# A change to a kernel

A Trainium2 kernel in raw Bass. Each change is traced through the code before it is run; then its result is given, and at the end why.

## The inputs

From the reference program:

~~~python
D_MODEL = 1024
BATCH = 1
SEQ = 128
DEPTH = 1
DEC_BATCH = 1
DEC_SEQ = 1024
PAST_LEN = 128
GRID_W = 64
N_HEADS = 16
HEAD_DIM = 64
D_RWKV = N_HEADS * HEAD_DIM
D_CONV = D_MODEL
CONV_W = 3
D_DECAY_LORA = 64
D_AAA_LORA = 64
D_GATE_LORA = 128
D_FF = 4 * D_MODEL
N_BRANCH = 2
D_IN_PROJ = 3 * D_RWKV + 2 * D_DECAY_LORA + 2 * D_AAA_LORA + D_GATE_LORA + 3 * D_CONV + N_BRANCH * D_MODEL
EPS = 1e-6
LNX_EPS = 64e-5
kernel_name = 'bidir_rwkv7_shortconv_flow_step'
_drawn_inputs = setup_inputs
def setup_inputs(seed: int = 0) -> dict:
    key = jax.random.key(seed)
    ks = jax.random.split(key, 32)
    def nrm(i, shape, scale):
        return scale * jax.random.normal(ks[i], shape, dtype=jnp.float32)
    st_shape = (DEC_BATCH, DEPTH, N_HEADS, HEAD_DIM, HEAD_DIM)
    return {
        'x_prompt': nrm(0, (BATCH, SEQ, D_MODEL), 1.0),
        'x_sample': nrm(1, (DEC_BATCH, DEC_SEQ, D_MODEL), 1.0),
        'state_rwkv_fwd': nrm(2, st_shape, 0.5),
        'state_rwkv_bwd': nrm(3, st_shape, 0.5),
        'c': nrm(4, (DEC_BATCH, D_MODEL), 1.0),
        'c_ctx': nrm(5, (D_MODEL,), 1.0),
        'norm1_g': 1.0 + nrm(6, (DEPTH, D_MODEL), 0.05),
        'norm2_g': 1.0 + nrm(7, (DEPTH, D_MODEL), 0.05),
        'w_ada': nrm(8, (DEPTH, D_MODEL, 6 * D_MODEL), 0.5 * D_MODEL ** -0.5),
        'b_ada': nrm(9, (DEPTH, 6 * D_MODEL), 0.02),
        'w_in': nrm(10, (DEPTH, D_MODEL, D_IN_PROJ), D_MODEL ** -0.5),
        'w0': -1.0 + nrm(11, (DEPTH, 2, D_RWKV), 0.3),
        'w2': nrm(12, (DEPTH, 2, D_DECAY_LORA, D_RWKV), 0.1),
        'a0': nrm(13, (DEPTH, 2, D_RWKV), 0.1),
        'a2': nrm(14, (DEPTH, 2, D_AAA_LORA, D_RWKV), 0.5 * D_AAA_LORA ** -0.5),
        'g2': nrm(15, (DEPTH, D_GATE_LORA, D_RWKV), D_GATE_LORA ** -0.5),
        'k_k': 0.85 + nrm(16, (DEPTH, D_RWKV), 0.05),
        'k_a': 1.0 + nrm(17, (DEPTH, D_RWKV), 0.05),
        'r_k': nrm(18, (DEPTH, N_HEADS, HEAD_DIM), 0.1),
        'lnx_w': 1.0 + nrm(19, (DEPTH, D_RWKV), 0.05),
        'lnx_b': nrm(20, (DEPTH, D_RWKV), 0.02),
        'conv_w': nrm(21, (DEPTH, CONV_W, D_CONV), CONV_W ** -0.5),
        'w_pa': nrm(22, (DEPTH, D_RWKV, D_MODEL), D_RWKV ** -0.5),
        'w_pb': nrm(23, (DEPTH, D_CONV, D_MODEL), D_CONV ** -0.5),
        'w_o': nrm(24, (DEPTH, D_MODEL, D_MODEL), D_MODEL ** -0.5),
        'w_ff1': nrm(25, (DEPTH, D_MODEL, D_FF), D_MODEL ** -0.5),
        'w_ff2': nrm(26, (DEPTH, D_FF, D_MODEL), D_FF ** -0.5),
        'final_norm_g': 1.0 + nrm(27, (D_MODEL,), 0.05),
    }
def setup_inputs(seed=0):
    import zlib
    import numpy as np
    out = dict(_drawn_inputs(seed))
    spreads = {}
    factors = {'state_rwkv_fwd': 8.0,
     'state_rwkv_bwd': 8.0,
     'k_k': 22.925,
     'lnx_w': 8.0,
     'lnx_b': 42.744,
     'norm2_g': 3.048}
    for name, (base, spread) in spreads.items():
        noise = np.random.default_rng([zlib.crc32(name.encode()), seed]).standard_normal(out[name].shape)
        drawn = base * np.exp(spread * noise) if base else spread * noise
        out[name] = __import__('jax').numpy.asarray(drawn.astype(out[name].dtype))
    for name, factor in factors.items():
        out[name] = (out[name] * factor).astype(out[name].dtype)
    return out
~~~

## The kernel

This version passes the check below. Parts that the changes do not touch are left out, as marked.

~~~python
from contextlib import ExitStack
import concourse.bass as bass
# ... lines 3 to 8 stand in the diff
D = 1024
KT = D // P
LAT, CTX = 1024, 128
T = LAT + CTX
G = 3
GN = T // G
C = 128
NC_LAT = LAT // C
NC = T // C
# ... lines 18 to 24 stand in the diff
RING = 4
LEVELS = 6
EPS = 1e-6
LNX_EPS = 64e-5
DECAY = 0.6065306597126334
N_ADA_FIRST = 16
N_PRO = N_ADA_FIRST + 3
PAIR_BLOCKS = 12
N_PAIR0 = N_PRO
# ... lines 34 to 40 stand in the diff
PL_G2, PL_W, PL_B, PL = 0, 128, 129, 130
K_ID, K_BO, K_ONE, K_OFF, K_TRI, K_M1, K_GM, K_ALL = [P * n for n in (0, 1, 2, 3, 9, 15, 16, 20)]
TURN = [("r", "A"), ("k", "A"), ("v", "A"), ("w0", "A"), ("a0", "A"), ("w1", "A"), ("a1", "A"), ("ks", "D"),
        ("bon", "A"), ("vt", "D"), ("za", "A"), ("mu", "D"), ("zb", "A"), ("var", "A"), ("g2", "D"),
        ("cc", "A"), ("ch", "D"), ("cb", "D")]
BEHIND = ("bon", "vt", "mu", "var", "g2")
FIRST = [g for g in TURN if g[0] not in BEHIND]
LAST = [g for g in TURN if g[0] in BEHIND]
STREAM = ["r", "k", "v", "za", "zb", "cc", "ch", "cb"]
class Turn:
    def __init__(self, groups, turns, i=0):
        self.groups = [n for n, _ in groups]
        self.eng = dict(groups)
        per = {e: G * sum(1 for _, x in TURN if x == e) for e in "AD"}
        first = {e: G * sum(1 for _, x in FIRST if x == e) for e in "AD"}
        self.full0 = (G * len(FIRST) if turns else 0) + G * len(TURN) * i
        self.ev0 = {e: (first[e] if turns else 0) + per[e] * i for e in "AD"}
    def full(self, name, cg):
        return self.full0 + (G * self.groups.index(name) + cg + 1)
    def emptied(self, name, cg=G - 1):
        e = self.eng[name]
        before = self.groups[:self.groups.index(name)]
        return e, self.ev0[e] + (G * sum(1 for n in before if self.eng[n] == e) + cg + 1)
# ... lines 64 to 72 left out
class Chain:
    def __init__(self, eng, sem):
        self.eng, self.sem, self.n, self.base, self.per = eng, sem, 0, 0, 0
    def step(self, ins):
        ins.then_inc(self.sem, 1)
        self.n += 1
    def settle(self):
        self.eng.wait_ge(self.sem, self.base + self.n)
    def enter(self, it, per):
        self.start, self.per = self.n, per
        self.base = it * per
    def leave(self, times):
        assert self.n - self.start == self.per, (self.n - self.start, self.per)
        self.n = self.start + times * self.per
        self.base = 0
def flow_step(nc, xs, xp, wblocks, pack, packl, vecs, csil_in, consts, gfin, y_out, yp_out, st_out):
    ctx = ExitStack()
    with ctx:
        def sem(name):
            return ctx.enter_context(nc.semaphore(name))
        def scratch(name, n=KT):
            return nc.dram_tensor(name, [n, P, T], F32, kind="Internal").ap()
        xt_d, xa_d, xb_d, ga_d, gb_d = (scratch(n) for n in ("xt_d", "xa_d", "xb_d", "ga_d", "gb_d"))
        banks = [ctx.enter_context(nc.psum_tensor(f"bank{i}", [P, 512], F32)) for i in range(8)]
        def sb(st, name, shape, dt=F32):
            return st.enter_context(nc.sbuf_tensor(name, shape, dt))
        ring = [sb(ctx, f"ring{s}", [P, KT, P]) for s in range(RING)]
        ident = sb(ctx, "ident", [P, P])
        bones = sb(ctx, "bones", [P, P])
        ones = sb(ctx, "ones", [P, P])
        mods = sb(ctx, "mods", [P, 48, 2])
# ... lines 104 to 107 left out
        mul2 = sb(ctx, "mul2", [P, KT, 2])
# ... lines 109 to 127 left out
        pro.close()
        pw = ExitStack()
# ... lines 130 to 132 left out
        rt, kt, kk, kds, yf = (sb(pw, n, [P, T]) for n in ("rt", "kt", "kk", "kds", "yf"))
# ... lines 134 to 140 left out
        cct, cv = (sb(pw, n, [P, T]) for n in ("cct", "cv"))
# ... lines 142 to 146 left out
        tmpst = ExitStack()
        thw = [sb(tmpst, f"thw{d}", [P, T]) for d in range(2)]
        tha = [sb(tmpst, f"tha{d}", [P, T]) for d in range(2)]
        cum, en, tmp, gat = (sb(tmpst, n, [P, T]) for n in ("cum", "en", "tmp", "gat"))
        tmpst.close()
        gmat = [[[sb(pw, f"gmat{q}{d}{h}", [P, 4, P]) for h in range(2)] for d in range(2)] for q in range(2)]
        ltc = [[sb(pw, f"ltc{q}{h}", [P, P]) for h in range(2)] for q in range(2)]
        xt = [[sb(pw, f"xt{q}{h}", [P, P]) for h in range(2)] for q in range(2)]
        tc, xtb, p1 = ([sb(pw, f"{n}{h}", [P, P]) for h in range(2)] for n in ("tc", "xtb", "p1"))
        tt = [[sb(pw, f"tt{q}{d}", [P, 2, P]) for d in range(2)] for q in range(2)]
# ... lines 157 to 176 stand in the diff
        names = """x_in cst_in mask_in pro_full pro_act pro_dve xt_out0 xt_out1 cst_ok ss_ok rs_a1 xnrm_ok csil_a csil_ok ada1_full
# ... lines 178 to 191 stand in the diff
            a, b = cg * GN, (cg + 1) * GN
            return [(a, min(b, LAT), 0)] + ([(LAT, b, 1)] if b > LAT else [])
        def cols(cg):
            return slice(cg * GN, (cg + 1) * GN)
        def diag(x):
            return x.rearrange("p h v -> p (h v)").rearrange("p (x v) -> p x v", v=HD)[:, 0::3, :]
# ... lines 198 to 201 left out
        def _(sp):
            def load(b, slot):
                sp.dma_start(ring[slot][:], wblocks[b]).then_inc(w_full[slot], 16)
            for dst, k in ((ident, K_ID), (bones, K_BO), (ones, K_ONE)):
                sp.dma_start(dst[:], consts[:, k:k + P]).then_inc(S["cst_in"], 16)
            sp.dma_start(csil[:], csil_in).then_inc(S["cst_in"], 16)
            sp.dma_start(vec[:], vecs).then_inc(S["cst_in"], 16)
            for i in range(NC_LAT):
                sp.dma_start(x0[:, i, :], xs[i * P:(i + 1) * P, :]).then_inc(S["x_in"], 16)
            sp.dma_start(x0[:, NC_LAT, :], xp).then_inc(S["x_in"], 16)
            for b in range(RING):
                load(b, b)
            sp.dma_start(cst[:], consts[:, K_OFF:]).then_inc(S["mask_in"], 16)
            for b in range(RING, N_PRO + RING):
                if b - RING < N_ADA_FIRST:
                    sp.wait_ge(S["ada1_full"], b - RING + 1)
                else:
                    sp.wait_ge(S["pro_full"], 2 * G * KT + G * (b - RING - N_ADA_FIRST + 1))
                load(b, b % RING)
            def turn(tu, p, behind):
                if behind is not None:
                    sp.wait_ge(S["s0_ok"], 2 * p)
                sp.dma_start(pk[:], pack[p]).then_inc(S["pk_in"], 16)
                if behind is not None:
                    sp.wait_ge(ev["D"], tu.ev0["D"])
                    sp.dma_start(pl[:], packl[behind]).then_inc(S["pl_in"], 16)
                for k in range(RING, PAIR_BLOCKS + RING):
                    name = STREAM[k - RING] if k - RING < len(STREAM) else None
                    if name:
                        sp.wait_ge(S["pj_full"], tu.full(name, G - 1))
                    else:
                        sp.wait_ge(S["ada_full"], 4 * p + (k - RING - len(STREAM) + 1))
                    load(PAIR_BLOCKS * p + (N_PAIR0 + k), (N_PAIR0 + k) % RING)
                    if name in ("za", "zb", "cb"):
                        e, n = tu.emptied(name)
                        dst, src, out = {"za": (ga_d, gat, "ga_out"), "zb": (gb_d, gat, "ga_out"), "cb": (xb_d, cv, "xb_out")}[name]
                        sp.wait_ge(ev[e], n)
                        sp.dma_start(dst[p], src[:]).then_inc(S[out], 16)
                    if name == "v" and behind is not None:
                        spill_states(behind)
                    if name == "zb" and behind is not None:
                        spill_branch(tu, behind)
            def spill_states(p):
                sp.wait_ge(S["sf_ok"], 4 * p + 4)
                for d in range(2):
                    sp.dma_start(st_out[d, p], sfin[:, d, :]).then_inc(S["sf_out"], 16)
            def spill_branch(tu, p):
                sp.wait_ge(ev["D"], tu.emptied("g2")[1])
                sp.dma_start(xa_d[p], yf[:]).then_inc(S["xa_out"], 16)
            turn(Turn(FIRST, False), 0, None)
            with sp.Fori(0, PAIRS - 1) as i:
                turn(Turn(TURN, True, i), i + 1, i)
            last = Turn(LAST, True, PAIRS - 1)
            sp.wait_ge(ev["D"], last.ev0["D"])
# ... lines 256 to 265 stand in the diff
            for c in range(KT):
                pool.wait_ge(S["pro_act"], G * (c + 1))
                pool.dma_start(xt_d[c], xt_s[:, c % 2, :]).then_inc(S[f"xt_out{c % 2}"], 16)
            pool.wait_ge(S["pro_full"], 2 * G * KT)
            def first_inverse(p, j, h):
                q = j % 2
                pool.wait_ge(S["gram_ok"], 4 * NC * p + (4 * j + 2 * h + 2))
                ch.step(nc.gpsimd.tensor_tensor(ltc[q][h][:], gmat[q][0][h][:, 0, :], gmat[q][1][h][:, 0, :], ALU.add))
                ch.settle()
                ch.step(nc.gpsimd.tensor_tensor(xt[q][h][:], ltc[q][h][:], m1c[:], ALU.mult))
                ch.settle()
                nc.gpsimd.tensor_tensor(xt[q][h][:], xt[q][h][:], ident[:], ALU.add).then_inc(S["xt0_ok"], 1)
# ... lines 278 to 297 left out
            with pool.Fori(0, PAIRS - 1) as i:
                ch.enter(i, POOL_PAIR)
                pair_scan(i)
            ch.leave(PAIRS - 1)
            pair_scan(PAIRS - 1)
            for name, n in (("xa_out", PAIRS), ("xb_out", PAIRS), ("ga_out", 2 * PAIRS), ("sf_out", 2 * PAIRS), ("xt_out0", KT // 2), ("xt_out1", KT // 2)):
                pool.wait_ge(S[name], 16 * n)
# ... lines 305 to 322 stand in the diff
                pool.dma_start(dst, yo[:, i * D:(i + 1) * D]).then_inc(S["fin_out"], 16)
            pool.wait_ge(S["fin_out"], 16 * NC)
        @block.tensor
        def _(pe):
            def mm(out, lhsT, rhs, start, stop):
                return nc.tensor.matmul(out, lhsT, rhs, start=start, stop=stop)
            def weights(b, it=0, per=0):
                pe.wait_ge(w_full[b % RING], it * (16 * per // RING) + 16 * (b // RING + 1))
                return ring[b % RING]
            pe.wait_ge(S["cst_in"], 5 * 16)
            pe.wait_ge(S["x_in"], 16 * NC)
            for c in range(KT):
                for cg in range(G):
                    n = G * c + cg
                    if n >= WAVE:
                        pe.wait_ge(S["pro_act"], n - WAVE + 1)
                    for i in range(G):
                        ins = nc.tensor.transpose(banks[n % WAVE][:, i * P:(i + 1) * P], x0[:, cg * G + i, c * P:(c + 1) * P], ident[:])
                    ins.then_inc(S["pro_full"], 1)
            pe.wait_ge(S["csil_ok"], 1)
            for b in range(N_ADA_FIRST):
                w = weights(b)
                for k in range(KT):
                    ins = mm(banks[6][:, 2 * b:2 * b + 2], w[:, k, :], csil[:, k, :], k == 0, k == KT - 1)
                ins.then_inc(S["ada1_full"], 1)
            pe.wait_ge(S["xnrm_ok"], 1)
            for c in range(KT):
                for cg in range(G):
                    n = G * (KT + c) + cg
                    if n - WAVE < G * KT:
                        pe.wait_ge(S["pro_act"], n - WAVE + 1)
                    else:
                        pe.wait_ge(S["pro_dve"], n - WAVE - G * KT + 1)
# ... lines 356 to 359 left out
            for b in range(3):
                w = weights(N_ADA_FIRST + b)
                for cg in range(G):
                    n = G * (2 * KT + b) + cg
                    if n - WAVE >= 2 * G * KT:
                        pe.wait_ge(S["pro_act"], n - WAVE - G * KT + 1)
# ... lines 366 to 394 left out
            def single(tu, name, lhsT, rhs):
                for cg in range(G):
                    e, n = tu.freed(name, cg)
                    pe.wait_ge(ev[e], n)
                    mm(banks[cg][:, :GN], lhsT, rhs[:, cols(cg)], True, True).then_inc(S["pj_full"], 1)
# ... lines 400 to 437 left out
            def scan(p, filler):
# ... lines 439 to 442 left out
                def serial_ur(j, d):
# ... lines 444 to 452 left out
                    mm(o, gmat[q][d][1][:, 2, :], vp[:, c, 1, :], False, True).then_inc(S["ur_full"], 1)
                def serial_u(j, d):
# ... lines 455 to 459 left out
                    mm(o, tt[q][d][:, 1, :], urp[d][:, 1, :], False, True).then_inc(S["u_full"], 1)
# ... lines 461 to 475 left out
                def gram(j, h, d):
# ... lines 477 to 485 left out
                    mm(banks[3][:, 2 * P:4 * P], bkp[d][h][:, C:2 * C], rhs, True, True).then_inc(S["gram_full"], 1)
# ... lines 487 to 492 left out
                def invert(j, lev, h, part):
# ... lines 494 to 501 left out
                    elif part == "left":
                        pe.wait_ge(S["tc_ok"], n)
                        mm(o, ltc[q][h][:], tc[h][:], True, True).then_inc(S["p1_full"], 1)
                    else:
                        pe.wait_ge(S["p1_ok"], n)
                        pe.wait_ge(S["xtb_ok"], n)
                        mm(o, p1[h][:], xtb[h][:], True, True).then_inc(S["dt_full"], 1)
# ... lines 509 to 552 left out
            with pe.Fori(0, PAIRS - 1) as i:
# ... lines 554 to 557 left out
            last = Turn(LAST, True, PAIRS - 1)
            begin(PAIRS - 1)
            scan(PAIRS - 1, none())
            prepare(last, None, PAIRS - 1)
            pe.wait_ge(S["ab_in"], 16 * 2 * KT)
            def wave(n0, it, per_it, b, per_b, src):
                w = weights(b, it, per_b)
                for cg in range(G):
                    n = n0 + cg
                    pe.wait_ge(S["o_free"], it * per_it + n + 1)
                    for k in range(KT):
                        ins = mm(banks[n % WAVE][:, :GN], w[:, k, :], src[:, k, cols(cg)], k == 0, k == KT - 1)
                    ins.then_inc(S["o_full"], 1)
            with pe.Fori(0, KT // 2) as i:
# ... lines 572 to 581 stand in the diff
                pe.wait_ge(S["sq_ok"], m + 1)
                for cg in range(G):
# ... lines 584 to 596 stand in the diff
                for c in range(KT):
                    ins = nc.tensor.transpose(banks[2 * (t % 3) + c // 4][:, (c % 4) * P:(c % 4 + 1) * P], x2[:, c, t * P:(t + 1) * P], ident[:])
                ins.then_inc(S["fin_full"], 1)
        @block.scalar
        def _(act):
            A = nc.scalar.activation
            ch = Chain(act, S["act_chain"])
            act.wait_ge(S["cst_in"], 5 * 16)
            A(cth[:], csil[:], ACT.Tanh, scale=0.5).then_inc(S["csil_a"], 1)
            act.wait_ge(S["x_in"], 16 * NC)
            for i in range(NC):
                A(xnrm[:, i, :], x0[:, i, :], ACT.Square, accum_out=ss1[:, i:i + 1]).then_inc(S["ss_ok"], 1)
            act.wait_ge(S["ss_ok"], NC)
            act.wait_ge(S["cst_ok"], 1)
            A(rs1[:], ss1[:], ACT.Sqrt, scale=1.0 / D, bias=eps_t[:, 0:1]).then_inc(S["rs_a1"], 1)
            for c in range(KT):
                if c >= 2:
                    act.wait_ge(S[f"xt_out{c % 2}"], 16 * (c // 2))
                for cg in range(G):
                    n = G * c + cg
                    act.wait_ge(S["pro_full"], n + 1)
                    A(xt_s[:, c % 2, cols(cg)], banks[n % WAVE][:, :GN], ACT.Copy).then_inc(S["pro_act"], 1)
            for b, (dst, f, sc) in enumerate(((wl, ACT.Tanh, 1.0), (al, ACT.Copy, 1.0), (gl, ACT.Tanh, 0.5))):
                for cg in range(G):
                    n = G * (2 * KT + b) + cg
                    act.wait_ge(S["pro_full"], n + 1)
                    A(dst[:, cols(cg)], banks[n % WAVE][:, :GN], f, scale=sc).then_inc(S["pro_act"], 1)
            def empty(tu, name, out, func, **kw):
                for cg in range(G):
                    act.wait_ge(S["pj_full"], tu.full(name, cg))
                    A(out(cg), banks[cg][:, :GN], func, **kw).then_inc(ev["A"], 1)
            def prepare(tu, it, behind):
                if it is not None:
# ... lines 630 to 633 left out
                    act.wait_ge(ev["D"], tu.emptied("ks")[1])
                    A(en[:], en[:], ACT.Sqrt).then_inc(S["nrms_ok"], 1)
# ... lines 636 to 651 left out
                if it is not None:
                    if behind is not None:
                        act.wait_ge(ev["D"], tu.emptied("g2")[1])
# ... lines 655 to 657 left out
            def decays(it, d):
                act.wait_ge(S["lw_ok"], 2 * it + d + 1)
                A(en[:], cum[:], ACT.Exp, scale=-1.0).then_inc(S["exp_ok"], 1)
                act.wait_ge(S["exp_ok"], 8 * it + (4 * d + 1))
                A(cum[:], cum[:], ACT.Exp).then_inc(S["exp_ok"], 1)
                A(thw[d][:], thw[d][:], ACT.Exp).then_inc(S["exp_ok"], 1)
                A(emid[d][:], mid[d][:], ACT.Exp).then_inc(S["exp_ok"], 1)
            def scan(p, tu):
                def at(j, d):
                    return 2 * NC * p + (2 * j + d + 1)
                def pads(j):
                    for h in range(2):
                        hs = slice(h * HD, (h + 1) * HD)
                        for d in range(2):
                            if j:
                                act.wait_ge(S["gram_full"], 4 * NC * p + (4 * (j - 1) + 2 * h + d + 1))
                            A(bkp[d][h][hs, :], bk[d][hs, chunk(d, j), :, :].rearrange("p x t -> p (x t)"), ACT.Copy).then_inc(S["pad_ok"], 1)
                def to_diag(dst, j, d, full, col, ok):
                    act.wait_ge(S[full], at(j, d))
                    A(diag(dst[d][:]), heads(banks[6 + d][:, col:col + P]), ACT.Copy).then_inc(S[ok], 1)
                def outputs(j, d):
# ... lines 679 to 682 left out
                    A((yf, yb)[d][:, c * C:(c + 1) * C], banks[6 + d][:, 3 * P:4 * P], ACT.Copy).then_inc(S["y_ok"], 1)
# ... lines 684 to 691 left out
                def tokens(j):
                    act.wait_ge(S["tok_full"], NC * p + j + 1)
                    A(tok[j % 2][:].rearrange("p d x c -> p (d x c)"), banks[3][:, :], ACT.Copy).then_inc(S["tok_ok"], 1)
                def projected(j):
# ... lines 696 to 698 left out
                    dst = vn[:, cg * G:(cg + 1) * G, :].rearrange("p t v -> p (t v)") if name == "v" else (rt if name == "r" else kt)[:, cols(cg)]
                    act.wait_ge(S["pj_full"], tu.full(name, cg))
                    A(dst, banks[cg][:, :GN], ACT.Copy).then_inc(ev["A"], 1)
# ... lines 702 to 716 left out
            empty(first, "r", lambda cg: rt[:, cols(cg)], ACT.Copy)
            empty(first, "k", lambda cg: kt[:, cols(cg)], ACT.Copy)
            act.wait_ge(S["zero_ok"], 1)
            empty(first, "v", lambda cg: vn[:, cg * G:(cg + 1) * G, :].rearrange("p t v -> p (t v)"), ACT.Copy)
            prepare(first, 0, None)
            with act.Fori(0, PAIRS - 1) as i:
                tu = Turn(TURN, True, i)
                act.wait_ge(S["s0_ok"], 2 * i + 2)
                scan(i, tu)
                prepare(tu, i + 1, i)
# ... lines 727 to 746 stand in the diff
                    A(squares[:, (2 * t + i) * 512:(2 * t + i + 1) * 512], banks[2 * (t % 3) + i][:, :], ACT.Square, accum_out=fss[:, t, i:i + 1]).then_inc(S["fin_sq"], 1)
                act.wait_ge(S["fin_sum"], t + 1)
                A(frs[:, t:t + 1], fss[:, t, 0:1], ACT.Sqrt, scale=1.0 / D, bias=eps_t[:, 0:1]).then_inc(S["fin_std"], 1)
        @block.vector
        def _(dve):
            V = nc.vector
            ch = Chain(dve, S["dve_chain"])
            mul, add, sub = ALU.mult, ALU.add, ALU.subtract
            stt = V.scalar_tensor_tensor
# ... lines 756 to 760 left out
            ch.step(V.tensor_scalar(cth[:], cth[:], 0.5, 0.5, mul, add))
            ch.settle()
# ... lines 763 to 765 left out
            ch.settle()
# ... lines 767 to 774 left out
            ch.step(V.tensor_tensor(mods[:, 0:16, :], banks[6][:, 0:32].rearrange("p (b c) -> p b c", c=2), bc(vec[:, 0:16], 2), add))
# ... lines 776 to 794 left out
            V.tensor_scalar(gl[:], gl[:], 0.5, 0.5, mul, add).then_inc(S["lora_ok"], 1)
# ... lines 796 to 806 left out
            def direction(tu, it, d):
# ... lines 808 to 821 left out
                V.tensor_tensor(thw[d][:], cum[:], thw[d][:], sub).then_inc(S["lw_ok"], 1)
# ... lines 823 to 840 left out
            def prepare(tu, it, behind):
                if behind is not None:
                    dve.wait_ge(S["y_ok"], 2 * NC * behind + 2 * NC)
                    V.tensor_tensor(yf[:], yf[:], yb[:], add).then_inc(S["yc_ok"], 1)
                if it is not None:
# ... lines 846 to 848 left out
                    V.tensor_scalar(half[:, 5:6], par(V_KA), -0.5, 1.0, mul, add).then_inc(S["half_ok"], 1)
# ... lines 850 to 855 left out
                    for cg in range(G):
                        full(tu, "ks", cg)
                        V.tensor_scalar(en[:, cols(cg)], banks[cg][:, :GN], 1e-12, None, ALU.max).then_inc(ev["D"], 1)
                if behind is not None:
                    filled(tu, "bon")
                    for cg in range(G):
                        full(tu, "vt", cg)
                        V.tensor_tensor(cv[:, cols(cg)], banks[cg][:, :GN], cct[:, cols(cg)], mul).then_inc(ev["D"], 1)
# ... lines 864 to 870 left out
                if behind is not None:
                    for cg in range(G):
                        full(tu, "mu", cg)
                        stt(yf[:, cols(cg)], banks[cg][:, :GN], -1.0 / HD, yf[:, cols(cg)], mul, add).then_inc(ev["D"], 1)
                    dve.wait_ge(ev["D"], tu.emptied("mu")[1])
                    V.tensor_tensor(cct[:], yf[:], yf[:], mul).then_inc(S["ysq_ok"], 1)
                if it is not None:
# ... lines 878 to 880 left out
                    stt(kds[:], kds[:], par(V_RK), rt[:], mul, mul).then_inc(S["prod_ok"], 1)
                if behind is not None:
# ... lines 883 to 892 left out
                    for cg in range(G):
                        full(tu, "g2", cg)
                        V.tensor_tensor(yf[:, cols(cg)], banks[cg][:, :GN], yf[:, cols(cg)], mul).then_inc(ev["D"], 1)
                if it is not None:
                    filled(tu, "cc")
                    for cg in range(G):
                        full(tu, "ch", cg)
                        V.tensor_tensor(cct[:, cols(cg)], banks[cg][:, :GN], cct[:, cols(cg)], mul).then_inc(ev["D"], 1)
                    dve.wait_ge(ev["D"], tu.emptied("ch")[1])
# ... lines 902 to 916 left out
                    for cg in range(G):
                        full(tu, "cb", cg)
                        V.tensor_tensor(cv[:, cols(cg)], banks[cg][:, :GN], cv[:, cols(cg)], mul).then_inc(ev["D"], 1)
                    dve.wait_ge(S["ada_full"], 4 * it + 4)
                    V.tensor_tensor(mods[:, bass.ds(4 * it + 16, 4), :], banks[7][:, 0:8].rearrange("p (b c) -> p b c", c=2),
                                    bc(vec[:, bass.ds(4 * it + 16, 4)], 2), add).then_inc(S["ada_ok"], 1)
# ... lines 923 to 925 left out
            def scan(p):
                def states(j, d):
# ... lines 928 to 932 left out
                    if j < NC_LAT:
# ... lines 934 to 936 left out
                        stt(new[:], new[:], gstep[d][:, c:c + 1], bones[:], mul, mul).then_inc(S["s_ok"], 1)
# ... lines 938 to 952 left out
                for j in range(NC):
                    q = j % 2
                    for lev in range(LEVELS):
# ... lines 956 to 969 left out
                        for h in range(2):
                            dve.wait_ge(S["dt_full"], at + h)
                            V.tensor_tensor(xt[q][h][:], banks[4 + h][:, 0:P], xt[q][h][:], add).then_inc(S["xt_ok"], 1)
# ... lines 973 to 975 left out
            with dve.Fori(0, PAIRS - 1) as i:
                ch.enter(i, CH_PAIR)
                scan(i)
                prepare(Turn(TURN, True, i), i + 1, i)
            ch.leave(PAIRS - 1)
            scan(PAIRS - 1)
            prepare(Turn(LAST, True, PAIRS - 1), None, PAIRS - 1)
            ch.step(V.tensor_scalar(mul2[:], mods[:, 32:40, :], 1.0, None, add))
            ch.settle()
            ch.step(V.tensor_tensor(mul2[:], mul2[:], bc(vec[:, 56:64], 2), mul))
# ... lines 986 to 993 stand in the diff
                    for x in range(2):
# ... lines 995 to 1017 stand in the diff
                        for a, b, kind in kinds(cg):
                            ins = stt(x2[:, m, a:b], banks[n % WAVE][:, a - cg * GN:b - cg * GN], hgt1[:, m, kind:kind + 1], xts[:, s % 2, a:b], mul, add)
                        ins.then_inc(S["o_free"], 1)
# ... lines 1021 to 1045 stand in the diff
            dve.wait_ge(S["gf_in"], 16)
            for t in range(NC):
                dve.wait_ge(S["fin_sq"], 2 * t + 2)
                V.tensor_tensor(fss[:, t, 0:1], fss[:, t, 0:1], fss[:, t, 1:2], add).then_inc(S["fin_sum"], 1)
                dve.wait_ge(S["fin_std"], t + 1)
                ch.step(V.reciprocal(frs[:, t:t + 1], frs[:, t:t + 1]))
                ch.settle()
                for i in range(2):
                    stt(yo[:, t * D + i * 512:t * D + (i + 1) * 512], banks[2 * (t % 3) + i][:, :], frs[:, t:t + 1],
                        gf[:, i * 512:(i + 1) * 512], mul, mul).then_inc(S["fin_free"], 1)
# ... lines 1056 to 1076 left out
def kernel(x_prompt, x_sample, state_rwkv_fwd, state_rwkv_bwd, c, c_ctx, norm1_g, norm2_g, w_ada, b_ada, w_in,
# ... lines 1078 to 1081 left out
    def col(w, n):
        return w[:, n * P:(n + 1) * P].reshape(KT, P, P).transpose(1, 0, 2).reshape(P, KT * P)
    wi, wada = np.asarray(w_in)[0], np.asarray(w_ada)[0]
    r1, r2, ro = np.asarray(w_pa)[0], np.asarray(w_pb)[0], np.asarray(w_o)[0]
    f1, f2 = np.asarray(w_ff1)[0], np.asarray(w_ff2)[0]
    blocks = [col(wada, n) for n in range(N_ADA_FIRST)] + [col(wi, 24 + n) for n in range(3)]
    for p in range(PAIRS):
        blocks += [col(wi, n + p) for n in (0, 8, 16, 51, 59, 35, 43, 27)]
        blocks += [col(wada, N_ADA_FIRST + 4 * p + n) for n in range(4)]
# ... lines 1091 to 1099 stand in the diff
    rows = [np.asarray(w0)[0, 0], np.asarray(w0)[0, 1], np.asarray(a0)[0, 0], np.asarray(a0)[0, 1], np.asarray(k_k)[0],
            np.asarray(k_a)[0], np.asarray(r_k)[0].reshape(D),
            np.asarray(conv_w)[0, 0], np.asarray(conv_w)[0, 1], np.asarray(conv_w)[0, 2]]
    for p in range(PAIRS):
        cs = slice(p * P, (p + 1) * P)
        for d, st in enumerate((state_rwkv_fwd, state_rwkv_bwd)):
            pack[p, d * HD:(d + 1) * HD, PK_W2 + d * P:PK_W2 + (d + 1) * P] = w2_[d][:, cs]
            pack[p, d * HD:(d + 1) * HD, PK_A2 + d * P:PK_A2 + (d + 1) * P] = a2_[d][:, cs]
            heads_ = np.asarray(st)[0, 0, 2 * p:2 * p + 2].transpose(0, 2, 1).reshape(P, HD)
# ... lines 1109 to 1111 left out
        for i, r in enumerate(rows):
            pack[p, :, PK_VEC + i] = r[cs]
    vecs = np.concatenate([np.asarray(b_ada)[0].reshape(48, P).T, np.asarray(norm1_g)[0].reshape(KT, P).T,
                           np.asarray(norm2_g)[0].reshape(KT, P).T], axis=1)
    cin = np.stack([np.asarray(c)[0].reshape(KT, P).T, np.asarray(c_ctx).reshape(KT, P).T], axis=2)
    gfin = np.broadcast_to(np.asarray(final_norm_g)[None, :], (P, D))
    nc = bacc.Bacc("TRN2", target_bir_lowering=False, num_devices=1)
    arrays = {"xs": np.asarray(x_sample)[0], "xp": np.asarray(x_prompt)[0], "wblocks": wblocks, "pack": pack, "packl": packl,
              "vecs": vecs, "cin": cin, "consts": constants(), "gfin": gfin}
    arrays = {f"in_{n}": np.ascontiguousarray(a) for n, a in arrays.items()}
    ins = [nc.dram_tensor(n, a.shape, mybir.dt.from_np(a.dtype), kind="ExternalInput").ap() for n, a in arrays.items()]
    outs = [nc.dram_tensor(n, s, F32, kind="ExternalOutput").ap()
            for n, s in (("y_out", (LAT, D)), ("yp_out", (CTX, D)), ("st_out", (2, PAIRS, P, HD)))]
    flow_step(nc, *ins, *outs)
    res = run_bass_kernel_spmd(nc, [arrays], core_ids=[0]).results[0]
    st = res["st_out"].reshape(2, 1, 1, 2 * PAIRS, HD, HD).transpose(0, 1, 2, 3, 5, 4)
    return (res["yp_out"].reshape(1, CTX, D), res["y_out"].reshape(1, LAT, D), np.ascontiguousarray(st[0]), np.ascontiguousarray(st[1]))
~~~

## The check

Each version is built for the chip and then run in the instruction-level simulator with its race detector on. The run must end, and the outputs must be finite and agree with the reference within bounds. A version can fail by a data race, a semaphore race, a deadlock, NaN or inf, wrong values, a read of memory that it has not written, or a refusal by the build. The simulator fills memory that was never written with NaN and refuses most reads of bytes that still belong to an earlier tile.

## Change 1, to the kernel above

~~~diff
--- before.py
+++ after.py
@@ -3,6 +3,7 @@
 from concourse import mybir
 F32 = mybir.dt.float32
 BF16 = mybir.dt.bfloat16
+F32R = mybir.dt.float32r
 ALU = mybir.AluOpType
 ACT = mybir.ActivationFunctionType
 P = 128
@@ -18,7 +19,8 @@
 PAIRS = 8
 HD = 64
 ROW = 64
-FFQ = 4
+FFE = 8
+HB = 4
 WAVE = 6
 CH_PAIR = 71
 POOL_PAIR = 36
@@ -34,7 +36,8 @@
 N_MIX0 = N_PAIR0 + PAIRS * PAIR_BLOCKS
 N_WO0 = N_MIX0 + 2 * KT
 N_FF0 = N_WO0 + KT
-N_BLOCKS = N_FF0 + FFQ * 2 * KT
+N_BLOCKS = N_FF0 + FFE * 2 * HB
+N_SPLIT = N_BLOCKS - N_WO0
 PK_W2, PK_A2, PK_ST, PK_VEC = 0, 256, 512, 640
 V_W0, V_A0, V_KK, V_KA, V_RK, V_CONV, N_VEC = 0, 2, 4, 5, 6, 7, 10
 PK = PK_VEC + N_VEC
@@ -157,20 +160,29 @@
         tok = [sb(pw, f"tok{q}", [P, 2, 2, P]) for q in range(2)]
         pw.close()
         pair_st.close()
+        later = ExitStack()
+        x2 = sb(later, "x2", [P, KT, T])
+        xn2_hi = sb(later, "xn2_hi", [P, KT, T], F32R)
+        xn2_raw = sb(later, "xn2_raw", [P, KT, T])
+        mix_raw = sb(later, "mix_raw", [P, KT, T])
+        later.close()
         fin = ExitStack()
         xa = sb(fin, "xa", [P, KT, T])
         xb = sb(fin, "xb", [P, KT, T])
-        mix = sb(fin, "mix", [P, KT, T])
-        x2 = sb(fin, "x2", [P, KT, T])
+        mix_hi = sb(fin, "mix_hi", [P, KT, T], F32R)
+        mix_lo = sb(fin, "mix_lo", [P, KT, T], F32R)
+        wsp = [[sb(fin, f"wsp{x}{q}", [P, KT, P], F32R) for x in range(2)] for q in range(2)]
         gts = sb(fin, "gts", [P, 2, 2, T])
         xts = sb(fin, "xts", [P, 2, T])
-        xn2, hid = xb, mix
+        mtmp = sb(fin, "mtmp", [P, GN])
+        xn2_lo = mix_hi
+        hid_hi, hid_lo = mix_lo[:, 0:HB, :], mix_lo[:, HB:, :]
         sq2 = gts[:, :, 0, :]
         rs2 = gts[:, 0, 1, :]
-        mtmp = sb(fin, "mtmp", [P, GN])
-        yo = xa[:, :, :].rearrange("p k t -> p (k t)")
-        gf = sb(fin, "gf", [P, D])
-        squares = hid[:, :, :].rearrange("p k t -> p (k t)")
+        hsq = gts[:, 0, 0, 0:2 * GN].rearrange("p (q t) -> p q t", q=2)
+        gf = gts[:, 1, 1, 0:D]
+        yo = xb[:, :, :].rearrange("p k t -> p (k t)")
+        squares = mix_raw[:, :, :].rearrange("p k t -> p (k t)")
         fss = sb(fin, "fss", [P, NC, 2])
         frs = sb(fin, "frs", [P, NC])
         fin.close()
@@ -178,14 +190,14 @@
             zero_ok lora_ok pk_in pl_in pj_full half_ok ada_full ada_ok kksq_ok nrms_ok lw_ok exp_ok prod_ok yc_ok vp_ok
             ysq_ok s0_ok gram_full gram_ok tok_full tok_ok pad_ok xt0_ok xtb_ok tr_full tc_ok p1_full p1_ok dt_full xt_ok tri_ok
             ur_full ur_ok u_full u_ok sy_full s_ok y_ok sf_ok xb_out xa_out ga_out sf_out act_chain dve_chain
-            pool_chain ab_in gt_in xt_in o_full o_free mix_ok sq_ok sum_full rs_a2 n2_ok h_ok
+            pool_chain ab_in gt_in xt_in0 xt_in1 wh_ok wl_ok o_full o_free raw_ok hi_ok mix_ok sq_ok sum_full rs_a2 xs_ok raw2_ok n2hi_ok n2_ok hsq_ok hhi_ok h_ok
             fin_full fin_sq fin_sum fin_std fin_free fin_out gf_in""".split()
         S = {n: ctx.enter_context(nc.semaphore(n)) for n in names}
         w_full = [ctx.enter_context(nc.semaphore(f"w_full{s}")) for s in range(RING)]
         ev = {e: ctx.enter_context(nc.semaphore(f"emptied_by_{e}")) for e in "AD"}
         NS = 2 * (NC - 1)
         NL = 2 * LEVELS
-        MIX_FILLS, WO_FILLS = 6 * KT, 3 * KT
+        MIX_FILLS, WO_FILLS, FF_FILLS = 6 * KT, 3 * KT, 3 * (HB + KT)
         def s_n(j, d):
             return 2 * (j if j < NC_LAT else j - 1) + d + 1
         def kinds(cg):
@@ -256,10 +268,14 @@
             sp.dma_start(pl[:], packl[PAIRS - 1]).then_inc(S["pl_in"], 16)
             spill_states(PAIRS - 1)
             spill_branch(last, PAIRS - 1)
-            with sp.Fori(0, (N_BLOCKS - N_MIX0 - RING) // RING) as i:
+            with sp.Fori(0, 2 * KT // RING) as i:
                 for s in range(RING):
                     sp.wait_ge(S["o_full"], G * RING * i + G * (s + 1))
                     load(RING * i + (N_MIX0 + RING + s), (N_MIX0 + s) % RING)
+            with sp.Fori(0, (N_SPLIT - RING) // RING) as i:
+                for s in range(RING):
+                    sp.wait_ge(S["wl_ok"], RING * i + s + 1)
+                    load(RING * i + (N_WO0 + RING + s), (N_WO0 + s) % RING)
         @block.gpsimd
         def _(pool):
             ch = Chain(pool, S["pool_chain"])
@@ -305,18 +321,30 @@
             for k in range(KT):
                 pool.dma_start(xa[:, k, :], xa_d[k]).then_inc(S["ab_in"], 16)
                 pool.dma_start(xb[:, k, :], xb_d[k]).then_inc(S["ab_in"], 16)
-            pool.dma_start(gf[:], gfin).then_inc(S["gf_in"], 16)
             for m in range(KT):
                 if m >= 2:
-                    pool.wait_ge(S["mix_ok"], m - 1)
+                    pool.wait_ge(S["raw_ok"], G * (m - 1))
                 pool.dma_start(gts[:, m % 2, 0, :], ga_d[m]).then_inc(S["gt_in"], 16)
                 pool.dma_start(gts[:, m % 2, 1, :], gb_d[m]).then_inc(S["gt_in"], 16)
+                if m < 2:
+                    pool.dma_start(xts[:, m, :], xt_d[m]).then_inc(S[f"xt_in{m}"], 16)
                 pool.wait_ge(S["gt_in"], 32 * (m + 1))
+            def low(b, it=0, per=0):
+                pool.wait_ge(S["wh_ok"], per * it + (b + 1))
+                nc.gpsimd.tensor_tensor(wsp[b % 2][1][:], ring[(N_WO0 + b) % RING][:], wsp[b % 2][0][:].bitcast(F32), ALU.subtract).then_inc(S["wl_ok"], 1)
+            low(0)
             for m in range(KT):
-                if m >= 2:
-                    pool.wait_ge(S["o_free"], WAVE + MIX_FILLS + G * (m - 1))
-                pool.dma_start(xts[:, m % 2, :], xt_d[m]).then_inc(S["xt_in"], 16)
-                pool.wait_ge(S["xt_in"], 16 * (m + 1))
+                if 2 <= m + 1 < KT:
+                    pool.wait_ge(S["o_free"], WAVE + MIX_FILLS + G * m)
+                    pool.dma_start(xts[:, (m + 1) % 2, :], xt_d[m + 1]).then_inc(S[f"xt_in{(m + 1) % 2}"], 16)
+                low(m + 1)
+            pool.wait_ge(S["sum_full"], KT)
+            pool.dma_start(gf[:], gfin).then_inc(S["gf_in"], 16)
+            with pool.Fori(0, FFE - 1) as i:
+                for b in range(2 * HB):
+                    low(KT + 1 + b, i, 2 * HB)
+            for b in range(2 * HB - 1):
+                low(N_SPLIT - 2 * HB + 1 + b)
             for i in range(NC):
                 pool.wait_ge(S["fin_free"], 2 * i + 2)
                 dst = y_out[i * P:(i + 1) * P, :] if i < NC_LAT else yp_out
@@ -572,10 +600,25 @@
                 for s in range(2):
                     wave(6 * s, i, 12, N_MIX0 + 2 * s, 4, xa)
                     wave(6 * s + 3, i, 12, N_MIX0 + 2 * s + 1, 4, xb)
-            pe.wait_ge(S["mix_ok"], KT)
+            pe.wait_ge(S["mix_ok"], G * KT)
+            def wave3(n0, it, per_it, b, per_b, ks, x, tail=0, ready=None):
+                if tail == 0:
+                    pe.wait_ge(S["wl_ok"], it * per_b + (b + 1))
+                hi, lo = wsp[b % 2]
+                for cg in range(G):
+                    n = n0 + cg
+                    pe.wait_ge(S["o_free"], it * per_it + n + 1)
+                    if ready:
+                        pe.wait_ge(S[ready[0]], it * ready[1] + (ready[2] + cg + 1))
+                    for k, kw in enumerate(ks):
+                        o = banks[n % WAVE][:, :GN]
+                        mm(o, hi[:, kw, :], x[0][:, k, cols(cg)], k == 0, False)
+                        mm(o, hi[:, kw, :], x[1][:, k, cols(cg)], False, False)
+                        ins = mm(o, lo[:, kw, :], x[0][:, k, cols(cg)], False, k == len(ks) - 1)
+                    ins.then_inc(S["o_full"], 1)
             with pe.Fori(0, KT // 4) as i:
                 for s in range(4):
-                    wave(MIX_FILLS + 3 * s, i, 12, N_WO0 + s, 4, mix)
+                    wave3(MIX_FILLS + 3 * s, i, 12, s, 4, range(KT), (mix_hi, mix_lo))
             n_ff = MIX_FILLS + WO_FILLS
             pe.wait_ge(S["o_free"], WAVE + n_ff)
             for m in range(KT):
@@ -584,13 +627,13 @@
                     ins = mm(banks[cg][:, :GN], ones[:], sq2[:, m % 2, cols(cg)], m == 0, m == KT - 1)
                 ins.then_inc(S["sum_full"], 1)
             pe.wait_ge(S["n2_ok"], KT)
-            with pe.Fori(0, FFQ) as i:
+            with pe.Fori(0, FFE) as i:
+                for s in range(HB):
+                    wave3(n_ff + 3 * s, i, FF_FILLS, KT + s, 2 * HB, range(KT), (xn2_hi, xn2_lo))
                 for s in range(KT):
-                    wave(n_ff + 3 * s, i, 6 * KT, N_FF0 + s, 2 * KT, xn2)
-                pe.wait_ge(S["h_ok"], G * KT * i + G * KT)
-                for s in range(KT):
-                    wave(n_ff + 3 * (KT + s), i, 6 * KT, N_FF0 + KT + s, 2 * KT, hid)
-            pe.wait_ge(S["o_free"], WAVE + n_ff + FFQ * 6 * KT)
+                    wave3(n_ff + 3 * (HB + s), i, FF_FILLS, KT + HB + s // 2, 2 * HB, range(HB * (s % 2), HB * (s % 2) + HB), (hid_hi, hid_lo),
+                          s % 2, ("h_ok", G * HB, G * (HB - 1)) if s == 0 else None)
+            pe.wait_ge(S["o_free"], WAVE + n_ff + FFE * FF_FILLS)
             for t in range(NC):
                 if t >= 3:
                     pe.wait_ge(S["fin_free"], 2 * (t - 3) + 2)
@@ -727,20 +770,51 @@
             act.wait_ge(S["s0_ok"], 2 * PAIRS)
             scan(PAIRS - 1, None)
             prepare(Turn(LAST, True, PAIRS - 1), None, PAIRS - 1)
-            n_sq = WAVE + MIX_FILLS
+            def high(b, it=0, per=0, before=0):
+                slot = (N_WO0 + b) % RING
+                act.wait_ge(w_full[slot], it * (16 * per // RING) + 16 * ((N_WO0 + b) // RING + 1))
+                if before is not None:
+                    act.wait_ge(S["o_full"], before)
+                A(wsp[b % 2][0][:], ring[slot][:], ACT.Copy).then_inc(S["wh_ok"], 1)
+            act.wait_ge(S["ab_in"], 16 * 2 * KT)
             for m in range(KT):
-                act.wait_ge(S["o_free"], n_sq + G * (m + 1))
+                for cg in range(G):
+                    act.wait_ge(S["raw_ok"], G * m + cg + 1)
+                    A(mix_hi[:, m, cols(cg)], mix_raw[:, m, cols(cg)], ACT.Copy).then_inc(S["hi_ok"], 1)
+                if m == KT - 2:
+                    high(0, before=None)
+            for m in range(KT):
+                high(m + 1, before=MIX_FILLS + G * m if m else None)
+                act.wait_ge(S["o_free"], WAVE + MIX_FILLS + G * (m + 1))
                 if m >= 2:
                     act.wait_ge(S["sum_full"], m - 1)
                 A(sq2[:, m % 2, :], x2[:, m, :], ACT.Square).then_inc(S["sq_ok"], 1)
             act.wait_ge(S["sum_full"], KT)
             for cg in range(G):
                 A(rs2[:, cols(cg)], banks[cg][:, :GN], ACT.Sqrt, scale=1.0 / D, bias=eps_t[:, 0:1]).then_inc(S["rs_a2"], 1)
-            with act.Fori(0, FFQ) as i:
-                for s in range(KT):
-                    for cg in range(G):
-                        act.wait_ge(S["o_free"], 6 * KT * i + (n_sq + WO_FILLS + G * s + cg + 1))
-                        A(hid[:, s, cols(cg)], hid[:, s, cols(cg)], ACT.Square).then_inc(S["h_ok"], 1)
+            for m in range(KT):
+                act.wait_ge(S["xs_ok"], m + 1)
+                for a, b, kind in ((0, LAT, 0), (LAT, T, 1)):
+                    ins = A(xn2_raw[:, m, a:b], xn2_raw[:, m, a:b], ACT.Identity,
+                            scale=mul2[:, m, kind:kind + 1], bias=mods[:, 24 + m, kind:kind + 1])
+                ins.then_inc(S["raw2_ok"], 1)
+                act.wait_ge(S["raw2_ok"], m + 1)
+                A(xn2_hi[:, m, :], xn2_raw[:, m, :], ACT.Copy).then_inc(S["n2hi_ok"], 1)
+            n_ff = MIX_FILLS + WO_FILLS
+            def hidden(it, s):
+                for cg in range(G):
+                    act.wait_ge(S["hsq_ok"], G * HB * it + (G * s + cg + 1))
+                    A(hid_hi[:, s, cols(cg)], hsq[:, (G * s + cg) % 2, :], ACT.Copy).then_inc(S["hhi_ok"], 1)
+            def feed_forward(it, last):
+                for b in range(2 * HB):
+                    used = n_ff + (G * b if b <= HB else G * HB + 2 * G * (b - HB))
+                    if not (last and b == 2 * HB - 1):
+                        high(KT + b + 1, it, 2 * HB, FF_FILLS * it + used)
+                    if b < HB:
+                        hidden(it, b)
+            with act.Fori(0, FFE - 1) as i:
+                feed_forward(i, False)
+            feed_forward(FFE - 1, True)
             for t in range(NC):
                 act.wait_ge(S["fin_full"], t + 1)
                 for i in range(2):
@@ -986,8 +1060,11 @@
             V.tensor_scalar(hgt1[:], mods[:, 16:24, :], 0.5, None, mul).then_inc(S["o_free"], WAVE)
             dve.wait_ge(S["o_free"], WAVE)
             ch.settle()
+            def mix_low(it, s, cg):
+                dve.wait_ge(S["hi_ok"], 2 * G * it + (G * s + cg + 1))
+                m = 2 * it + s
+                V.tensor_tensor(mix_lo[:, m, cols(cg)], mix_raw[:, m, cols(cg)], mix_hi[:, m, cols(cg)].bitcast(F32), sub).then_inc(S["mix_ok"], 1)
             with dve.Fori(0, KT // 2) as i:
-                ch.enter(i, 4)
                 for s in range(2):
                     m = 2 * i + s
                     dve.wait_ge(S["gt_in"], 64 * i + 32 * s + 32)
@@ -995,23 +1072,22 @@
                         for cg in range(G):
                             n = 6 * s + 3 * x + cg
                             dve.wait_ge(S["o_full"], 12 * i + n + 1)
+                            raw = mix_raw[:, m, cols(cg)]
                             if x == 0:
-                                stt(mix[:, m, cols(cg)], gts[:, s, 0, cols(cg)], 1.0, banks[n % WAVE][:, :GN], add, mul).then_inc(S["o_free"], 1)
+                                stt(raw, gts[:, s, 0, cols(cg)], 1.0, banks[n % WAVE][:, :GN], add, mul).then_inc(S["o_free"], 1)
                             else:
+                                if cg:
+                                    dve.wait_ge(S["raw_ok"], 2 * G * i + (G * s + cg))
                                 stt(mtmp[:], gts[:, s, 1, cols(cg)], 1.0, banks[n % WAVE][:, :GN], add, mul).then_inc(S["o_free"], 1)
                                 dve.wait_ge(S["o_free"], 12 * i + (WAVE + n + 1))
-                                ins = V.tensor_tensor(mix[:, m, cols(cg)], mix[:, m, cols(cg)], mtmp[:], add)
-                                if cg < 2:
-                                    ch.step(ins)
-                                    ch.settle()
-                                else:
-                                    ins.then_inc(S["mix_ok"], 1)
-                                    dve.wait_ge(S["mix_ok"], 2 * i + s + 1)
-            ch.leave(KT // 2)
+                                V.tensor_tensor(raw, raw, mtmp[:], add).then_inc(S["raw_ok"], 1)
+                                if cg:
+                                    mix_low(i, s, cg - 1)
+                    mix_low(i, s, G - 1)
             with dve.Fori(0, KT // 4) as i:
                 for s in range(4):
                     m = 4 * i + s
-                    dve.wait_ge(S["xt_in"], 64 * i + 16 * s + 16)
+                    dve.wait_ge(S[f"xt_in{s % 2}"], 32 * i + 16 * (s // 2) + 16)
                     for cg in range(G):
                         n = MIX_FILLS + 3 * s + cg
                         dve.wait_ge(S["o_full"], 12 * i + (n + 1))
@@ -1021,25 +1097,36 @@
             dve.wait_ge(S["rs_a2"], G)
             ch.step(V.reciprocal(rs2, rs2))
             ch.settle()
+            def norm_low(m):
+                dve.wait_ge(S["n2hi_ok"], m + 1)
+                V.tensor_tensor(xn2_lo[:, m, :], xn2_raw[:, m, :], xn2_hi[:, m, :].bitcast(F32), sub).then_inc(S["n2_ok"], 1)
             for m in range(KT):
-                for a, b, kind in ((0, LAT, 0), (LAT, T, 1)):
-                    ch.step(stt(xn2[:, m, a:b], x2[:, m, a:b], mul2[:, m, kind:kind + 1], rs2[:, a:b], mul, mul))
-                ch.settle()
-                for a, b, kind in ((0, LAT, 0), (LAT, T, 1)):
-                    ins = V.tensor_scalar(xn2[:, m, a:b], xn2[:, m, a:b], mods[:, 24 + m, kind:kind + 1], None, add)
-                ins.then_inc(S["n2_ok"], 1)
-            dve.wait_ge(S["n2_ok"], KT)
+                V.tensor_tensor(xn2_raw[:, m, :], x2[:, m, :], rs2, mul).then_inc(S["xs_ok"], 1)
+                if m >= 2:
+                    norm_low(m - 2)
+            norm_low(KT - 2)
+            norm_low(KT - 1)
             n_ff = MIX_FILLS + WO_FILLS
-            with dve.Fori(0, FFQ) as i:
+            def hidden_low(it, n):
+                s, cg = n // G, n % G
+                dve.wait_ge(S["hhi_ok"], G * HB * it + (n + 1))
+                V.tensor_tensor(hid_lo[:, s, cols(cg)], hsq[:, n % 2, :], hid_hi[:, s, cols(cg)].bitcast(F32), sub).then_inc(S["h_ok"], 1)
+            with dve.Fori(0, FFE) as i:
+                for n in range(G * HB):
+                    bank = banks[(n_ff + n) % WAVE][:, :GN]
+                    dve.wait_ge(S["o_full"], FF_FILLS * i + (n_ff + n + 1))
+                    if n >= 2:
+                        dve.wait_ge(S["h_ok"], G * HB * i + (n - 1))
+                    V.tensor_scalar(hsq[:, n % 2, :], bank, 0.0, None, ALU.max).then_inc(S["o_free"], 1)
+                    dve.wait_ge(S["o_free"], FF_FILLS * i + (WAVE + n_ff + n + 1))
+                    V.tensor_tensor(hsq[:, n % 2, :], hsq[:, n % 2, :], hsq[:, n % 2, :], mul).then_inc(S["hsq_ok"], 1)
+                    if n:
+                        hidden_low(i, n - 1)
+                hidden_low(i, G * HB - 1)
                 for s in range(KT):
                     for cg in range(G):
-                        n = n_ff + 3 * s + cg
-                        dve.wait_ge(S["o_full"], 6 * KT * i + (n + 1))
-                        V.tensor_scalar(hid[:, s, cols(cg)], banks[n % WAVE][:, :GN], 0.0, None, ALU.max).then_inc(S["o_free"], 1)
-                for s in range(KT):
-                    for cg in range(G):
-                        n = n_ff + 3 * (KT + s) + cg
-                        dve.wait_ge(S["o_full"], 6 * KT * i + (n + 1))
+                        n = n_ff + G * (HB + s) + cg
+                        dve.wait_ge(S["o_full"], FF_FILLS * i + (n + 1))
                         for a, b, kind in kinds(cg):
                             ins = stt(x2[:, s, a:b], banks[n % WAVE][:, a - cg * GN:b - cg * GN], mods[:, 40 + s, kind:kind + 1], x2[:, s, a:b], mul, add)
                         ins.then_inc(S["o_free"], 1)
@@ -1091,9 +1178,11 @@
     for m in range(KT):
         blocks += [col(r1, m), col(r2, m)]
     blocks += [col(ro, m) for m in range(KT)]
-    for q in range(FFQ):
-        blocks += [col(f1, q * KT + m) for m in range(KT)]
-        blocks += [col(f2[q * D:(q + 1) * D], m) for m in range(KT)]
+    for e in range(FFE):
+        blocks += [col(f1, e * HB + m) for m in range(HB)]
+        for m in range(0, KT, 2):
+            both = f2[e * HB * P:(e + 1) * HB * P, m * P:(m + 2) * P].reshape(HB, P, 2, P)
+            blocks.append(both.transpose(1, 2, 0, 3).reshape(P, KT * P))
     wblocks = np.stack(blocks).reshape(N_BLOCKS, P, KT, P)
     w2_, a2_, g2_ = np.asarray(w2)[0], np.asarray(a2)[0], np.asarray(g2)[0]
     pack, packl = np.zeros((PAIRS, P, PK), np.float32), np.zeros((PAIRS, P, PL), np.float32)
~~~

### Trace

1. The hunks, in order.
- F32R is added, FFQ is replaced by FFE=8 and HB=4, the formula of N_BLOCKS changes and N_SPLIT is added.
- A `later` stack (x2, xn2_hi, xn2_raw, mix_raw) is closed before `fin`. `fin` holds xa, xb, mix_hi, mix_lo and wsp; hsq and gf become views of gts, yo of xb, squares of mix_raw.
- Semaphores: xt_in splits in two; wh_ok, wl_ok, raw_ok, hi_ok, xs_ok, raw2_ok, n2hi_ok, hsq_ok and hhi_ok are new.
- sp: the tail load loop becomes two loops.
- pool: xts loads move, gf moves, `low` is added.
- pe: `wave3` replaces `wave` for w_o and the feed-forward.
- act: `high`, the mix copies, the norm affine, `hidden`.
- dve: mix_low, norm_low, hidden_low, hsq.
- host: f2 blocks are repacked.

2. Overlay. Each [P,KT,T] buffer is 8·1152·4 = 36864 bytes. Both stacks start at the same offset, so x2=xa, xn2_hi=xb, xn2_raw=mix_hi (=xn2_lo) and mix_raw=mix_lo (=hid_hi, hid_lo). Does x2 overwrite xa while PE reads it? The first x2 write waits for o_full of a w_o fill, and PE reaches that only after all mix waves. The Trainium skill's TensorE page says matmuls complete in program order, so this is closed.

3. Space. fin: 147456 + wsp 16384 + gts 18432 + xts 9216 + mtmp 1536 + about 108 = 193132 bytes. The permanent part that is printed: ring 16384, three matrices 1536, mods 384, mul2 64 = 18368. The sum is 211500, against the about 208 KiB that the skill's SBUF page gives as usable. Small permanent tensors (vec at 64 columns = 256, hgt1 64, eps_t and the like) bring it to about 212000. The remaining declarations are left out, so about 1 KiB of margin cannot be proved. Nothing printed exceeds the limit.

4. Ring. N_MIX0=115, N_WO0=131, N_FF0=139, N_BLOCKS=203, N_SPLIT=72. The first loop has 4 trips and loads 119..134; trip 0 waits o_full 3, 6, 9, 12. The second has 17 trips and loads 135..202, waiting wl_ok 1..68. A slot is reloaded after `low` has read it, and `low` waits wh_ok, so act's read is done too. Slot (131+s)%4 equals that of 135+s. Every block is loaded once.

5. Split weights. act makes blocks 0 (at m=6), 1..8, then 9..16 per pass up to 71. pool does low(0), low(1..8), seven trips of 9+8i.., then 65..71. Is wsp[b%2] overwritten while PE reads block b-2? high(m+1) waits MIX_FILLS+3m: for m=3, block 4 waits blocks 0..2. In feed-forward, b=0 waits 72 (block 7 used); b=4 waits n_ff+12 (block 11); b=5 waits n_ff+18 (block 12, two tails of 3 fills); b=7 waits n_ff+30 (block 14); the next trip's b=0 waits n_ff+36 (block 15). All are exactly two back. The low half follows through wh_ok. w_full for block 0 is 16·(131//4+1)=528, and each trip adds 32, for two loads per slot.

6. Mix. For each cg: raw is written, mtmp is written, the o_free wait covers both, and the add increments raw_ok. mtmp reuse: cg=1, 2 wait raw_ok; cg=0 of the next m follows mix_low(G-1), whose hi_ok comes after act saw raw_ok. mix_lo is written in place over mix_raw after act's copy. pool refills gts at m=2 after raw_ok 3, all column groups of m=0. Closed.

7. xts. The loads of m=0,1 now go out early. They follow the printed waits for xa_out and the other spills, which come after the last dve g2 work, so the scan's users of that region are finished. m+1=2 waits o_free 6+48+3, the release of m=0. dve waits 32i+16(s//2)+16 on the slot's own semaphore: m=6 (i=1, s=2) needs 64, four loads into slot 0. No two DMAs share a count in flight.

8. Norm. dve writes x2·rs2 into xn2_raw (the old mix_hi); PE finished reading mix_hi before sum_full KT, hence before rs_a2. act applies mul2 and mods[24+m] in place over two column ranges, with raw2_ok on the second. Does that cover the first? The skill's PSUM page calls the ScalarE queue strict FIFO, so the second's completion follows the first. dve then subtracts into the same bytes after n2hi_ok. PE waits n2_ok 8. The formula equals the old one.

9. Feed-forward. Fills n=0..11 go through hsq slot n%2. n=2 waits h_ok 12i+1, so hidden_low(0) is done, and that follows act's copy. At the next trip's n=0, is slot 0 free? dve already saw o_full of the second half, which PE gives after h_ok 12(i+1). PE at s=0, cg=0 waits 12i+10, covering s=3, cg=0 (n=9); cg=2 waits 12i+12. hid of trip i+1 is written after o_full of its own first half, later than all reads of trip i. FF_FILLS=36 and n_ff=72 are multiples of 6, so the banks agree across trips. Final o_free is 6+72+288.

10. Deadlock, first trip. act: high(9) needs o_full 72, then hidden(0); high(10) needs n_ff+3, which PE gives from block 8 alone. Block 9 needs low(9); pool first waits sum_full 8, which needs neither block 8 nor 9. high(12) needs n_ff+9: PE's fills 6..8 need fills 0..2 released, which dve does before it needs act beyond hidden(0). Hidden(3) follows, then high(13). On the last pass b=7 is skipped, matching low's end at 71. No cycle is found.

11. Late views. sq2 occupies gts[:,:,0], rs2 gts[:,0,1], gf gts[:,1,1,0:1024], hsq gts[:,0,0,0:768]. gf loads after sum_full 8, when the gates are dead. hsq starts after the sums have been read. squares reaches 18·512=9216=8·1152. yo overlies xn2_hi only after the last wave. No overlap is live.

12. Operands and host. Every F32R matmul operand is written under an F32R name, with lhsT and rhs alike; subtractions read hi as F32. GpSimd touches SBUF only. hi·hi, hi·lo and lo·hi drop only lo·lo. f2 is transposed to (p, x, hb, col), so column block 4x+hb is `kw = HB*(s%2)+k`. The dve chain's removed enter/leave had balanced, and its later steps are unrolled.

13. Forecast. The riskiest new access is act's overwrite of wsp at b=5..7 while PE reads tail weights; `G * HB + 2 * G * (b - HB)` closes it. The tight space and the builder's view of F32R remain as residual doubt. The version should pass.

Verdict before the run: it passes the check (chance of passing: 82 in 100).

### Result

The version deadlocked.

~~~text
DeadlockException: Deadlock detected!
simulate(): machine quiescent with 7 timeline(s) still parked — deadlock:
  Core 0: PE waits for PL, PL waits for ACT, ACT waits for PE.
  The program has branches, so an instruction said to be still to come may never run.
  Core 0: PE is stuck at I-11853 (FusedRegOps, just before kernel.py:356): wl_ok (Sem166) is 4 and must be >= 5. PL I-1622 (TensorTensor, kernel.py:334) would add 1, but PL is stuck at it; 19 more instructions would add to it.
  Core 0: PL is stuck at I-1622 (TensorTensor, kernel.py:334): wh_ok (Sem165) is 4 and must be >= 5. ACT I-8274 (Activation, kernel.py:778) would add 1, but comes 2 instructions after I-8271, where ACT is stuck; 19 more instructions would add to it.
  Core 0: ACT is stuck at I-8271 (Activation, kernel.py:791): sum_full (Sem173) is 0 and must be >= 1. PE I-6404 (Matmult, kernel.py:356) would add 1, but comes 308 instructions after I-11853, where PE is stuck; 7 more instructions would add to it.
  Core 0: DVE is stuck at I-11893 (FusedRegOps, just before kernel.py:1095): o_full (Sem167) is 60 and must be >= 61. PE I-6091 (Matmult, kernel.py:356) adds 1 on each pass of its loop, and PE is stuck in that loop at I-11853; 47 more instructions would add to it.
  Core 0: SP is stuck at I-11834 (FusedRegOps, just before kernel.py:216): wl_ok (Sem166) is 4 and must be >= 5. PL I-1622 (TensorTensor, kernel.py:334) would add 1, but PL is stuck at it; 19 more instructions would add to it.
~~~

## Trying a fix

ACT stands at `sum_full` 0 of 1, the wait `m - 1` for m = 2 before the third square. It has run `high(0)` to `high(3)`, so `wh_ok` is 4. GpSimd's `low(4)` needs 5, PE's fifth w_o block needs `wl_ok` 5, and `o_full` rests at 60 = `MIX_FILLS` 48 plus four blocks of 3. PE forms the column sums only after all eight w_o blocks, but `high(4)` is in ACT's next pass, behind that wait. The change set this off by putting `high(m + 1, ...)` into the square loop, whose `sum_full` wait was harmless while PE took weights from the ring. ACT must split all w_o weights before it waits for a sum. Separate loops supply that; each `high` keeps its `before` wait, so the two `wsp` slots suffice.

~~~diff
--- before.py
+++ after.py
@@ -786,4 +786,5 @@
             for m in range(KT):
                 high(m + 1, before=MIX_FILLS + G * m if m else None)
+            for m in range(KT):
                 act.wait_ge(S["o_free"], WAVE + MIX_FILLS + G * (m + 1))
                 if m >= 2:
~~~

`high(4)` to `high(8)` now wait only for their ring loads and for the w_o block two back, neither of which needs a square, so PE reaches the sums and frees `sq2` alternately. `high(8)` waits `o_full` 69, block 6. In the feed-forward each `high` needs fills whose releases rest on earlier `hidden` calls, so no like cycle is seen. No count or space changes. A race, or wrong values in the feed-forward or final views that never ran, remains the risk. Chance of passing: 85 in 100.

The patched version passed the check.

The run confirms the cause, and shows the feed-forward and final views, which the deadlock had hidden, passing the check; the patched version was not run on a chip. The patch cures the fault: ACT reaches `high(4)` without any sum. It gives up an overlap: the first two squares, which could be issued among the w_o blocks, now follow `high(8)`. That is more than the fault asks: those two squares wait for no sum and could have stayed among the splits. Only the squares from m = 2 on had to move behind the last w_o split.

## Why change 1 failed

The deciding rule is from the code: each engine's stream runs in order, and a wait can never be met if every increment that could meet it depends, directly or through other engines, on work that stands behind the wait. Before the change w_o used `wave` on `ring`, and ACT made no weights, so PE reached its sums without ACT's squares. A chip would hang too; the Trainium skill's page on debugging hangs names unsatisfiable semaphore waits as a cause.

The trace in hindsight. Step 10 is the false one. It begins the deadlock check at `high(9)` and closes with "No cycle is found", assuming the eight w_o trips had finished. It says Pool's `sum_full` 8 wait "needs neither block 8 nor 9", but never asks what `sum_full` 1 needs. As to block 8 the clause is itself wrong for ACT's half: the eighth square stands behind `high(8)` in ACT's stream. Step 13's "should pass" rests on step 10.

Step 5 gives `o_full` counts for `high(m+1)`, but leaves out the two other waits in the same loop body. Writing out ACT's trip m=2 beside PE's w_o loop would have shown the ring. Every line of this is printed, in the hunks for ACT, GpSimd and PE.

Step 3's space doubt is settled by a build that reached the simulator, and the patched version passed with the same buffers.

To carry over. When an engine newly produces an operand for another engine's loop, recheck each old wait in the producer's loop: if its increment stands behind a wait of the consumer for the new operand, here after the consumer's whole loop, run the early trips of both by hand.
